# Router tail of the MoE layer: per-expert token counts given another PSUM bank, and the first expert's row index moved ahead of the gate weights

A Trainium2 kernel in raw Bass, reviewed for correctness before it was run.

## The reference

~~~python
import jax
import jax.numpy as jnp
from jax import lax
import numpy as np
D_MODEL = 1024
BATCH = 1
SEQ = 128
DEPTH = 2
DEC_BATCH = 1
DEC_SEQ = 256
PAST_LEN = 128
GRID_W = 64
HEAD_DIM = 64
ROPE_BASE = 10000.0
QBLOCK = 128
A_HEADS = 8
A_KV_HEADS = 2
WINDOW = 128
B_HEADS = 8
B_DK = 64
B_DV = 64
RET_CHUNK = 128
C_HEADS = 16
NB_ROWS = 8
NB_COLS = 16
D_FF = 2816
N_EXPERTS = 8
TOP_K = 2
D_FF_EXPERT = 2816
N_EVEN = (DEPTH + 1) // 2
N_ODD = DEPTH // 2
EPS = 1e-6
NEG = -1e30
A_Q = A_HEADS * HEAD_DIM
A_KV = A_KV_HEADS * HEAD_DIM
B_QK = B_HEADS * B_DK
B_V = B_HEADS * B_DV
IN_EVEN = A_Q + 2 * A_KV + 2 * B_QK + 2 * B_V
MIX_EVEN = A_Q + B_V
C_W = C_HEADS * HEAD_DIM
kernel_name = 'hybrid_diffusion_prefix_step'
def _rmsnorm(x, g):
    xf = x.astype(jnp.float32)
    y = xf * lax.rsqrt(jnp.mean(xf * xf, axis=-1, keepdims=True) + EPS)
    return (y * g.astype(jnp.float32)).astype(x.dtype)
def _adaln(cvec, w, b):
    m = (jax.nn.silu(cvec) @ w + b).reshape(-1, 1, 6 * D_MODEL)
    return jnp.split(m, 6, axis=-1)
def _modulate(h, shift, scale):
    return h * (1 + scale) + shift
def _rotate_half(x, ang):
    f = ang.shape[-1]
    xf = x.astype(jnp.float32)
    x1, x2 = xf[..., :f], xf[..., f:]
    cos = jnp.cos(ang)[:, None, :]
    sin = jnp.sin(ang)[:, None, :]
    return jnp.concatenate([x1 * cos - x2 * sin, x1 * sin + x2 * cos], axis=-1).astype(x.dtype)
def _rope2d(x):
    T = x.shape[1]
    half = HEAD_DIM // 2
    nf = half // 2
    t = jnp.arange(T)
    row = (t // GRID_W).astype(jnp.float32)
    col = (t % GRID_W).astype(jnp.float32)
    inv = ROPE_BASE ** (-jnp.arange(nf, dtype=jnp.float32) / nf)
    return jnp.concatenate([_rotate_half(x[..., :half], row[:, None] * inv),
                            _rotate_half(x[..., half:], col[:, None] * inv)], axis=-1)
def _softmax_sink(s, sink):
    if sink is None:
        return jax.nn.softmax(s, axis=-1)
    col = jnp.broadcast_to(sink, s.shape[:-1] + (1,))
    return jax.nn.softmax(jnp.concatenate([col, s], axis=-1), axis=-1)[..., 1:]
def _context_attention(q, k, v, sink):
    B, L, H, d = q.shape
    G = k.shape[2]
    rep = H // G
    nb = L // QBLOCK
    qb = q.reshape(B, nb, QBLOCK, G, rep, d).transpose(1, 0, 2, 3, 4, 5)
    sink_b = None if sink is None else sink.astype(jnp.float32).reshape(1, G, rep, 1, 1)
    def block(qblk):
        s = jnp.einsum('bqgrd,bkgd->bgrqk', qblk, k, preferred_element_type=jnp.float32) * d ** -0.5
        p = _softmax_sink(s, sink_b)
        return jnp.einsum('bgrqk,bkgd->bqgrd', p.astype(v.dtype), v)
    o = lax.map(block, qb)
    return o.transpose(1, 0, 2, 3, 4, 5).reshape(B, L, H * d)
def _window_attention(q, k, v, ck, cv, sink):
    B, T, H, d = q.shape
    G = k.shape[2]
    rep = H // G
    nb = T // QBLOCK
    Lc = ck.shape[1]
    def band(x):
        xp = jnp.pad(x, ((0, 0), (QBLOCK, QBLOCK), (0, 0), (0, 0))).reshape(B, nb + 2, QBLOCK, G, d)
        return jnp.concatenate([xp[:, :-2], xp[:, 1:-1], xp[:, 2:]], axis=2)
    kb, vb = band(k), band(v)
    qb = q.reshape(B, nb, QBLOCK, G, rep, d)
    scale = d ** -0.5
    s_loc = jnp.einsum('bnqgrd,bnkgd->bngrqk', qb, kb, preferred_element_type=jnp.float32) * scale
    s_ctx = jnp.einsum('bnqgrd,bkgd->bngrqk', qb, ck, preferred_element_type=jnp.float32) * scale
    n = jnp.arange(nb)[:, None, None]
    qpos = n * QBLOCK + jnp.arange(QBLOCK)[None, :, None]
    kpos = n * QBLOCK - QBLOCK + jnp.arange(3 * QBLOCK)[None, None, :]
    mask = (jnp.abs(kpos - qpos) <= WINDOW) & (kpos >= 0) & (kpos < T)
    s_loc = jnp.where(mask[None, :, None, None], s_loc, NEG)
    sink_b = sink.astype(jnp.float32).reshape(1, 1, G, rep, 1, 1)
    p = _softmax_sink(jnp.concatenate([s_ctx, s_loc], axis=-1), sink_b).astype(v.dtype)
    o = (jnp.einsum('bngrqk,bkgd->bnqgrd', p[..., :Lc], cv)
         + jnp.einsum('bngrqk,bnkgd->bnqgrd', p[..., Lc:], vb))
    return o.reshape(B, T, H * d)
def _retention_scan(q, k, v, log_g, s0):
    B, H, T, dk = q.shape
    dv = v.shape[-1]
    C = RET_CHUNK
    n = T // C
    idx = jnp.arange(C, dtype=jnp.float32)
    lg = log_g[:, None]
    q_dec = jnp.exp(lg * (idx + 1.0))[:, :, None]
    k_dec = jnp.exp(lg * (C - 1.0 - idx))[:, :, None]
    diff = idx[:, None] - idx[None, :]
    dmask = jnp.where(diff >= 0, jnp.exp(log_g[:, None, None] * jnp.maximum(diff, 0.0)), 0.0)
    chunk_dec = jnp.exp(log_g * C)[:, None, None]
    def chunks(x):
        return x.reshape(B, H, n, C, x.shape[-1]).transpose(2, 0, 1, 3, 4)
    def step(S, inp):
        qc, kc, vc = inp
        att = jnp.einsum('bhqd,bhkd->bhqk', qc, kc) * dmask
        o = jnp.einsum('bhqk,bhkv->bhqv', att, vc) + jnp.einsum('bhqd,bhdv->bhqv', qc * q_dec, S)
        S = S * chunk_dec + jnp.einsum('bhkd,bhkv->bhdv', kc * k_dec, vc)
        return S, o
    S, o = lax.scan(step, s0, (chunks(q), chunks(k), chunks(v)))
    return o.transpose(1, 2, 0, 3, 4).reshape(B, H, T, dv), S
def _retention_branch(qr, kr, vr, gr, lg_f, lg_b, s0f, s0b):
    B, L, _ = qr.shape
    def heads(x, dh):
        return x.reshape(B, L, B_HEADS, dh).transpose(0, 2, 1, 3).astype(jnp.float32)
    q = heads(qr, B_DK)
    k = heads(kr, B_DK) * B_DK ** -0.5
    v = heads(vr, B_DV)
    lf = jax.nn.log_sigmoid(lg_f.astype(jnp.float32))
    lb = jax.nn.log_sigmoid(lg_b.astype(jnp.float32))
    of, sf = _retention_scan(q, k, v, lf, s0f.astype(jnp.float32))
    ob, sb = _retention_scan(q[:, :, ::-1], k[:, :, ::-1], v[:, :, ::-1], lb, s0b.astype(jnp.float32))
    o = of + ob[:, :, ::-1]
    mu = jnp.mean(o, axis=-1, keepdims=True)
    var = jnp.mean(jnp.square(o - mu), axis=-1, keepdims=True)
    o = (o - mu) * lax.rsqrt(var + EPS)
    o = o.transpose(0, 2, 1, 3).reshape(B, L, B_V).astype(gr.dtype)
    return jax.nn.silu(gr) * o, sf.astype(qr.dtype), sb.astype(qr.dtype)
def _even_project(h, w_in):
    B, L, _ = h.shape
    sizes = [A_Q, A_KV, A_KV, B_QK, B_QK, B_V, B_V]
    offs = [int(o) for o in np.cumsum(sizes)[:-1]]
    qa, ka, va, qr, kr, vr, gr = jnp.split(h @ w_in, offs, axis=-1)
    qa = qa.reshape(B, L, A_HEADS, HEAD_DIM)
    ka = ka.reshape(B, L, A_KV_HEADS, HEAD_DIM)
    va = va.reshape(B, L, A_KV_HEADS, HEAD_DIM)
    return qa, ka, va, qr, kr, vr, gr
def _even_mixer_context(h, w_in, w_out, sink, lg_f, lg_b):
    B = h.shape[0]
    qa, ka, va, qr, kr, vr, gr = _even_project(h, w_in)
    oa = _context_attention(qa, ka, va, sink)
    zero = jnp.zeros((B, B_HEADS, B_DK, B_DV), jnp.float32)
    orr, sf, sb = _retention_branch(qr, kr, vr, gr, lg_f, lg_b, zero, zero)
    out = jnp.concatenate([oa, orr], axis=-1) @ w_out
    return out, ka, va, sf, sb
def _even_mixer_latent(h, ck, cv, s0f, s0b, w_in, w_out, sink, lg_f, lg_b):
    qa, ka, va, qr, kr, vr, gr = _even_project(h, w_in)
    oa = _window_attention(_rope2d(qa), _rope2d(ka), va, ck, cv, sink)
    orr, _, _ = _retention_branch(qr, kr, vr, gr, lg_f, lg_b, s0f, s0b)
    return jnp.concatenate([oa, orr], axis=-1) @ w_out
def _odd_project(h, w_qkv):
    B, L, _ = h.shape
    q, k, v = jnp.split(h @ w_qkv, 3, axis=-1)
    shp = (B, L, C_HEADS, HEAD_DIM)
    return q.reshape(shp), k.reshape(shp), v.reshape(shp)
def _odd_mixer_context(h, w_qkv, w_out):
    q, k, v = _odd_project(h, w_qkv)
    return _context_attention(q, k, v, None) @ w_out, k, v
def _neighborhood_attention(q, k, v, ck, cv, rpb):
    B, T, H, d = q.shape
    R = T // GRID_W
    WR = min(NB_ROWS, R)
    Lc = ck.shape[1]
    r = jnp.arange(R)
    krow = jnp.clip(r - WR // 2, 0, R - WR)[:, None] + jnp.arange(WR)[None, :]
    cq = jnp.arange(GRID_W)
    cstart = jnp.clip(cq - NB_COLS // 2, 0, GRID_W - NB_COLS)
    col_ok = (cq[None, :] >= cstart[:, None]) & (cq[None, :] < cstart[:, None] + NB_COLS)
    qg = q.reshape(B, R, GRID_W, H, d)
    kg = k.reshape(B, R, GRID_W, H, d)[:, krow]
    vg = v.reshape(B, R, GRID_W, H, d)[:, krow]
    scale = d ** -0.5
    s_nb = jnp.einsum('brqhd,brjkhd->brhqjk', qg, kg, preferred_element_type=jnp.float32) * scale
    dr = krow - r[:, None] + NB_ROWS - 1
    dc = jnp.clip(cq[None, :] - cq[:, None], 1 - NB_COLS, NB_COLS - 1) + NB_COLS - 1
    bias = rpb.astype(jnp.float32)[:, dr[:, None, :, None], dc[None, :, None, :]]
    s_nb = s_nb + bias.transpose(1, 0, 2, 3, 4)[None]
    s_nb = jnp.where(col_ok[:, None, :], s_nb, NEG).reshape(B, R, H, GRID_W, WR * GRID_W)
    s_ctx = jnp.einsum('brqhd,bkhd->brhqk', qg, ck, preferred_element_type=jnp.float32) * scale
    p = jax.nn.softmax(jnp.concatenate([s_ctx, s_nb], axis=-1), axis=-1).astype(v.dtype)
    p_nb = p[..., Lc:].reshape(B, R, H, GRID_W, WR, GRID_W)
    o = (jnp.einsum('brhqk,bkhd->brqhd', p[..., :Lc], cv)
         + jnp.einsum('brhqjk,brjkhd->brqhd', p_nb, vg))
    return o.reshape(B, T, H * d)
def _odd_mixer_latent(h, ck, cv, w_qkv, w_out, rpb):
    q, k, v = _odd_project(h, w_qkv)
    return _neighborhood_attention(q, k, v, ck, cv, rpb) @ w_out
def _swiglu(h, w_gu, w_down):
    g, u = jnp.split(h @ w_gu, 2, axis=-1)
    return (jax.nn.silu(g) * u) @ w_down
def _moe(h, w_router, w_gu, w_down):
    logits = jnp.einsum('bld,de->ble', h, w_router, preferred_element_type=jnp.float32)
    top_v, top_i = lax.top_k(logits, TOP_K)
    gates = jax.nn.softmax(top_v, axis=-1)
    comb = jnp.sum(jax.nn.one_hot(top_i, N_EXPERTS, dtype=jnp.float32) * gates[..., None], axis=-2)
    comb = comb.astype(h.dtype)
    out = jnp.zeros_like(h)
    for e in range(N_EXPERTS):
        out = out + comb[..., e:e + 1] * _swiglu(h, w_gu[e], w_down[e])
    return out
def setup_inputs(seed: int = 0) -> dict:
    key = jax.random.key(seed)
    ks = jax.random.split(key, 32)
    def nrm(i, shape, scale):
        return jax.random.normal(ks[i], shape, jnp.float32) * scale
    D = D_MODEL
    base = jnp.asarray(np.log(2.0 ** (5 + np.arange(B_HEADS)) - 1.0), jnp.float32)
    return {
        'x_prompt': nrm(0, (BATCH, SEQ, D), 1.0),
        'x_sample': nrm(1, (DEC_BATCH, DEC_SEQ, D), 1.0),
        'cache_a_k': nrm(2, (DEC_BATCH, N_EVEN, PAST_LEN, A_KV_HEADS, HEAD_DIM), 1.0),
        'cache_a_v': nrm(3, (DEC_BATCH, N_EVEN, PAST_LEN, A_KV_HEADS, HEAD_DIM), 1.0),
        'state_ret_fwd': nrm(4, (DEC_BATCH, N_EVEN, B_HEADS, B_DK, B_DV), 1.0),
        'state_ret_bwd': nrm(5, (DEC_BATCH, N_EVEN, B_HEADS, B_DK, B_DV), 1.0),
        'cache_c_k': nrm(6, (DEC_BATCH, N_ODD, PAST_LEN, C_HEADS, HEAD_DIM), 1.0),
        'cache_c_v': nrm(7, (DEC_BATCH, N_ODD, PAST_LEN, C_HEADS, HEAD_DIM), 1.0),
        'c': nrm(8, (DEC_BATCH, D), 1.0),
        'c_ctx': nrm(9, (D,), 1.0),
        'mod_w': nrm(10, (DEPTH, D, 6 * D), D ** -0.5),
        'mod_b': nrm(11, (DEPTH, 6 * D), 0.02),
        'norm1_g': 1.0 + nrm(12, (DEPTH, D), 0.02),
        'norm2_g': 1.0 + nrm(13, (DEPTH, D), 0.02),
        'final_g': 1.0 + nrm(14, (D,), 0.02),
        'ev_w_in': nrm(15, (N_EVEN, D, IN_EVEN), D ** -0.5),
        'ev_w_out': nrm(16, (N_EVEN, MIX_EVEN, D), MIX_EVEN ** -0.5),
        'ev_sink': nrm(17, (N_EVEN, A_HEADS), 0.5),
        'ev_ret_logit_fwd': base + nrm(18, (N_EVEN, B_HEADS), 0.1),
        'ev_ret_logit_bwd': base + nrm(19, (N_EVEN, B_HEADS), 0.1),
        'ev_ffn_w_gu': nrm(20, (N_EVEN, D, 2 * D_FF), D ** -0.5),
        'ev_ffn_w_down': nrm(21, (N_EVEN, D_FF, D), D_FF ** -0.5),
        'od_w_qkv': nrm(22, (N_ODD, D, 3 * C_W), D ** -0.5),
        'od_w_out': nrm(23, (N_ODD, C_W, D), C_W ** -0.5),
        'od_rpb': nrm(24, (N_ODD, C_HEADS, 2 * NB_ROWS - 1, 2 * NB_COLS - 1), 0.1),
        'od_w_router': nrm(25, (N_ODD, D, N_EXPERTS), D ** -0.5),
        'od_moe_w_gu': nrm(26, (N_ODD, N_EXPERTS, D, 2 * D_FF_EXPERT), D ** -0.5),
        'od_moe_w_down': nrm(27, (N_ODD, N_EXPERTS, D_FF_EXPERT, D), D_FF_EXPERT ** -0.5),
    }
def reference(x_prompt, x_sample, cache_a_k, cache_a_v, state_ret_fwd, state_ret_bwd, cache_c_k, cache_c_v,
              c, c_ctx, mod_w, mod_b, norm1_g, norm2_g, final_g, ev_w_in, ev_w_out, ev_sink,
              ev_ret_logit_fwd, ev_ret_logit_bwd, ev_ffn_w_gu, ev_ffn_w_down, od_w_qkv, od_w_out, od_rpb,
              od_w_router, od_moe_w_gu, od_moe_w_down):
    xp, xs = x_prompt, x_sample
    a_k, a_v, r_f, r_b, c_k, c_v = [], [], [], [], [], []
    for i in range(DEPTH):
        j = i // 2
        mp = _adaln(c_ctx, mod_w[i], mod_b[i])
        ms = _adaln(c, mod_w[i], mod_b[i])
        hp = _modulate(_rmsnorm(xp, norm1_g[i]), mp[0], mp[1])
        hs = _modulate(_rmsnorm(xs, norm1_g[i]), ms[0], ms[1])
        if i % 2 == 0:
            op, ka, va, sf, sb = _even_mixer_context(hp, ev_w_in[j], ev_w_out[j], ev_sink[j],
                                                     ev_ret_logit_fwd[j], ev_ret_logit_bwd[j])
            os_ = _even_mixer_latent(hs, cache_a_k[:, j], cache_a_v[:, j], state_ret_fwd[:, j],
                                     state_ret_bwd[:, j], ev_w_in[j], ev_w_out[j], ev_sink[j],
                                     ev_ret_logit_fwd[j], ev_ret_logit_bwd[j])
            a_k.append(ka)
            a_v.append(va)
            r_f.append(sf)
            r_b.append(sb)
        else:
            op, kc, vc = _odd_mixer_context(hp, od_w_qkv[j], od_w_out[j])
            os_ = _odd_mixer_latent(hs, cache_c_k[:, j], cache_c_v[:, j], od_w_qkv[j], od_w_out[j], od_rpb[j])
            c_k.append(kc)
            c_v.append(vc)
        xp = xp + mp[2] * op
        xs = xs + ms[2] * os_
        hp = _modulate(_rmsnorm(xp, norm2_g[i]), mp[3], mp[4])
        hs = _modulate(_rmsnorm(xs, norm2_g[i]), ms[3], ms[4])
        if i % 2 == 0:
            fp = _swiglu(hp, ev_ffn_w_gu[j], ev_ffn_w_down[j])
            fs = _swiglu(hs, ev_ffn_w_gu[j], ev_ffn_w_down[j])
        else:
            fp = _moe(hp, od_w_router[j], od_moe_w_gu[j], od_moe_w_down[j])
            fs = _moe(hs, od_w_router[j], od_moe_w_gu[j], od_moe_w_down[j])
        xp = xp + mp[5] * fp
        xs = xs + ms[5] * fs
    y_prompt = _rmsnorm(xp, final_g)
    y_sample = _rmsnorm(xs, final_g)
    new_a_k = jnp.stack(a_k, axis=1)
    new_a_v = jnp.stack(a_v, axis=1)
    new_ret_fwd = jnp.stack(r_f, axis=1)
    new_ret_bwd = jnp.stack(r_b, axis=1)
    new_c_k = jnp.stack(c_k, axis=1)
    new_c_v = jnp.stack(c_v, axis=1)
    return (y_prompt, y_sample, new_a_k, new_a_v, new_ret_fwd, new_ret_bwd, new_c_k, new_c_v)
_drawn_inputs = setup_inputs
def setup_inputs(seed=0):
    import zlib
    import numpy as np
    out = dict(_drawn_inputs(seed))
    spreads = {}
    factors = {'final_g': 7.888, 'ev_sink': 8.0, 'od_rpb': 3.055}
    for name, (base, spread) in spreads.items():
        noise = np.random.default_rng([zlib.crc32(name.encode()), seed]).standard_normal(out[name].shape)
        drawn = base * np.exp(spread * noise) if base else spread * noise
        out[name] = jnp.asarray(drawn.astype(out[name].dtype))
    for name, factor in factors.items():
        out[name] = (out[name] * factor).astype(out[name].dtype)
    return out
~~~

## The kernel before

This version passed the check below.

Parts that the change does not touch are left out, as marked.

~~~python
from contextlib import ExitStack
import numpy as np
import concourse.bass as bass
from concourse import mybir
F32 = mybir.dt.float32
F32R = mybir.dt.float32r
I32 = mybir.dt.int32
U32 = mybir.dt.uint32
ALU = mybir.AluOpType
ACT = mybir.ActivationFunctionType
AX = mybir.AxisListType.X
P = 128
D = 1024
KD = D // P
T = 3
DH = 64
GRID_W = 64
A_HEADS, A_KV_HEADS, B_HEADS, C_HEADS = 8, 2, 8, 16
A_Q, A_KV, B_W = A_HEADS * DH, A_KV_HEADS * DH, B_HEADS * DH
NB_ROWS, NB_COLS = 8, 16
C_W = C_HEADS * DH
IN_EVEN = A_Q + 2 * A_KV + 4 * B_W
O_QA, O_KA, O_VA = 0, A_Q, A_Q + A_KV
O_QR = O_VA + A_KV
O_KR, O_VR, O_GR = O_QR + B_W, O_QR + 2 * B_W, O_QR + 3 * B_W
FF = 2816
E = 8
EPS = 1e-6
NEG = -1e30
SCALE = DH ** -0.5
RAW = 6
HL = 3
BLK = 1024
SB = 4
FS = 512
NS = -(-FF // FS)
FF_PH = []
# ... lines 38 to 42 left out
GB = FF_PH[-1][2] + FF_PH[-1][3]
DB = FF // P
EB = GB + DB
RM = 11
OV = 32
CAP = P + OV
XT = 2
FAR = 1 << 20
MODS, MOD_PER, MOD_FROM = 12, 2, 4
IN_COLUMNS = [0, 1, 3, 4, 6, 7, 9, 10]
IN_ROWS = [_q for _q in range(MODS) if _q not in IN_COLUMNS]
IN_BLOCKS = IN_EVEN * KD // BLK
B_OUT0 = IN_BLOCKS
B_FFN = B_OUT0 + 2 * SB
B_QKV = B_FFN + EB
B_OUT1 = B_QKV + 6 * SB
B_MOE = B_OUT1 + 2 * SB
MOD_AFTER = {}
for _j in range(2 * KD, 6 * KD):
    MOD_AFTER.setdefault(MOD_FROM + (_j - 2 * KD) // MOD_PER, []).append(_j)
SEQ = [("m", _j) for _j in range(2 * KD)] + [("w", _b) for _b in range(HL)]
# ... lines 64 to 70 left out
POS = {_x: _p for _p, _x in enumerate(SEQ)}
assert len(POS) == MODS * KD + B_MOE
MOD_IN_ATT = {3 + _i: 7 * KD + _i for _i in range(2 * KD)}
assert EB % RM == 0 and T * P - CAP <= XT * P
assert IN_EVEN % 512 == 256 and EB % RAW == 0 and EB % HL == 0
PADW = 127
DR = 7
GATE_AT = 3
CONSTS = {}
_at = 0
for _name, _n in (("ident", P), ("ones", P), ("before", P), ("slots", CAP), ("experts", E), ("orow", E), ("tok", T), ("sel", 6 * P),
                  ("ropec", 2 * DH), ("ropes", 2 * DH), ("mask0", 2 * 3 * P), ("ahead", P), ("behind", P),
                  ("is_ahead", P), ("is_behind", P), ("decay_at", 2 * P), ("kcol", 2), ("cmask", GRID_W)):
    CONSTS[_name] = (_at, _n)
    _at += _n
NCONST = _at
def constants():
# ... lines 88 to 92 left out
    put("ident", np.eye(P))
    put("ones", np.ones((P, P)))
    put("before", i[:, None] < i[None, :])
    put("slots", np.tile(np.arange(CAP), (P, 1)))
    put("experts", np.tile(np.arange(E), (P, 1)))
    put("tok", (np.arange(T)[None, :] * P + i[:, None]) - FAR)
    put("orow", np.tile(np.arange(E) * OV - P - FAR, (P, 1)))
# ... lines 100 to 120 left out
    put("decay_at", np.tile(np.concatenate([i + 1, P - i]), (P, 1)))
# ... lines 122 to 128 left out
def build(nc, a, outs):
# ... lines 130 to 133 left out
    mods = nc.dram_tensor("mods_scratch", [MODS, P, 2 * P], F32).ap()
    over = nc.dram_tensor("over_scratch", [E * OV, D], F32).ap()
    rows = nc.dram_tensor("rows_scratch", [T * P, D], F32).ap()
    padded = nc.dram_tensor("rpb_scratch", [C_HEADS * DR, PADW], F32).ap()
    with ExitStack() as ctx:
        def sem(name):
            return ctx.enter_context(nc.semaphore(name))
# ... lines 141 to 149 left out
        first = ctx.enter_context(nc.sbuf_tensor("first", [P, 16], F32))
# ... lines 151 to 169 left out
        posm = sb("posm", [P, T, E + 1])
        counts = sb("counts", [1, E + 1], I32)
        gk = sb("gk", [P, 2, T])
        orow = sb("orow", [P, 2, T], U32)
# ... lines 174 to 213 left out
        m2 = sb("m2", [P, T, E])
        msk = sb("msk", [P, T, E])
        rt = sb("rt", [P, 8, T])
        om = sb("om", [P, 2, T, E])
# ... lines 218 to 257 left out
        SS = sb("SS", [P, 2, 4, DH])
# ... lines 259 to 278 left out
        cm = sb("cm", [P, GRID_W])
        assert max(ff_top, top0, top[0], moe_top) <= nc.sbuf_usable_end, (ff_top, top0, top[0], nc.sbuf_usable_end)
        ps = ctx.enter_context(nc.psum_tensor("ps", [P, 8, 512], F32))
        def cst(name):
            o, n = CONSTS[name]
            base = CONSTS["ropec"][0]
            return keep[:, o:o + n] if o < base else more[:, o - base:o - base + n]
        ident = cst("ident")
        w_loaded = [sem(f"w_loaded{i}") for i in range(RAW)]
        hi_done = sem("hi_done")
# ... lines 289 to 414 left out
        pos_ps = sem("pos_ps")
        routed = sem("routed")
        acc_z = sem("acc_z")
        oh_v = sem("oh_v")
# ... lines 419 to 491 left out
        IN_CH = chunks(range(IN_BLOCKS), IN_EVEN)
        QKV_CH = chunks(range(B_QKV, B_OUT1), 3 * C_W)
        OUT_CH = [chunks(range(B_OUT0, B_FFN), D), chunks(range(B_OUT1, B_MOE), D)]
        def mod_bank(q):
            return 6 + q % 2 if q < 6 else 4 if q < 9 else 6
        MOD_DONE = {b: js[-1] // KD for b, js in MOD_AFTER.items() if js[-1] % KD == KD - 1}
        TURN_LO = [0, 8, 14, 22, 30, 36, 44]
        TURN_HI = [0, 16, 22, 38, 54, 60, 76]
        TURN_OF = (0, 2, 3, 5)
        X_BANK = ((2, 0, 1), (3, 4, 5))
        X_ORDER = [(0, 0), (0, 1), (1, 0), (1, 1), (2, 0), (3, 0), (2, 1), (3, 1)] + \
                  [(k, c) for k in range(4, KD) for c in range(2)]
        X_TILE0 = 1 + X_ORDER.index((3, 0))
        X_READY = [1 + max(X_ORDER.index((k, c)) for c in range(2)) for k in range(KD)]
# ... lines 506 to 510 left out
        BEFORE = [sum(p % RAW == s for p in range(len(SEQ))) * 16 for s in range(RAW)]
        G_END = {ph[2] + ph[3]: ph[0] for ph in FF_PH if ph[1] == 0}
        U_END = {ph[2] + ph[3]: ph[0] for ph in FF_PH if ph[1] == 1}
        TURN = {ph[2] + ph[3] - 1: ph[0] - 1 for ph in FF_PH if ph[1] == 0 and ph[0]}
# ... lines 515 to 518 left out
        WIDTH = {ph[0]: ph[5] for ph in FF_PH}
        Y_LAST = 1
        SCATTER = {b: i for i, b in enumerate((4, 6, 8, 13, 15, 17))}
        OVER_AT = 1
        OH_TURN = GB + 1
        ONE_HOT = GB + 2
        INDEX = GB + 5
        GATHER = {GB + 13: 0, GB + 15: 1}
        GROUPS = {n: min(4, n // P) for n in WIDTH.values()}
        GN_ROOT = 12
        GM_DONE = [0, T * len(IN_CH)]
# ... lines 530 to 576 left out
        def _(pool):
# ... lines 578 to 587 left out
            pool.dma_start(x[:, 1:3, :], tiles_of(x_sample[0])).then_inc(x_in, 16)
            o1 = CONSTS["ones"][0]
            pool.wait_ge(mr_z, 1)
            for q in range(3):
# ... lines 592 to 625 left out
            def norm_mods(n):
                rows_of = [(64, 3 * n + 2)]
                if n == 1:
                    rows_of += [(66, 2)]
                pool.wait_ge(mod_out, 16 * (1 + max(IN_ROWS.index(q) for _, q in rows_of)))
                for row, q in rows_of:
                    pool.dma_start(mrow[row:row + 2, :].rearrange("p (j n) -> p j n", j=4),
# ... lines 633 to 709 left out
            pool.wait_ge(yo_out, 64 * E)
            pool.wait_ge(routed, 2)
            for c in range(2):
                for t in range(T):
# ... lines 714 to 722 left out
        def _(pe):
# ... lines 724 to 857 left out
            def attention(lay):
# ... lines 859 to 907 left out
                N = 6 * npair
# ... lines 909 to 1036 left out
            def index():
                for w, c in ((P, 0), (OV, 1)):
                    for m in range(T):
                        mm = nc.tensor.matmul(ps[0:w, 6, c:c + 1], oh[:, m, P * c:P * c + w], cst("tok")[:, m:m + 1],
                                              start=(m == 0), stop=(m == T - 1))
                return mm
# ... lines 1043 to 1064 left out
            def scatter_last(e, i, within=True):
# ... lines 1066 to 1069 left out
                if isinstance(e, int) or i > 1:
                    pe.wait_ge(sc_v, e * 6 + max(i - 1, 0))
                scatter(i // 2, i % 2).then_inc(sc_ps, 1)
            def expert(e, more):
# ... lines 1074 to 1212 left out
            turn_columns((0, 1), ((6, 0), (7, 0)))
            dense(IN_CH, 0, turn=0)
            retention()
            pe.wait_ge(rope_done, 2)
            pe.wait_ge(kdup_v, 4)
            pe.wait_ge(kv_in, 64)
            attention(0)
            pe.wait_ge(at_done, 12)
            pe.wait_ge(mod_ev, 9)
            turn_columns((3, 4, 6, 7), ((6, 0), (6, 2 * P), (7, 0), (7, 2 * P)))
            turn_in(1, lambda t, k: proj0[:, t, P * k:P * (k + 1)] if k < 4 else
                    proj0[:, t, O_QR + P * (k - 4):O_QR + P * (k - 3)], lambda t: pe.wait_ge(mix_done, t + 1))
            pe.wait_ge(tin_lo, TURN_LO[2])
            dense(OUT_CH[0], None, after=gate_first)
            mod_all(9)
            turn_x(1)
            feed(T, B_FFN, 2)
            mod_all(10)
            turn_x(2)
            dense(QKV_CH, GM_DONE[1], 4, lambda: prep(1, 0),
                  lambda b: gate_early(2) if b == B_QKV + GATE_AT - 1 else None, turn=3)
            pe.wait_ge(gm_ev, GM_DONE[1] + T * len(QKV_CH) - 4)
            attention(1)
            pe.wait_ge(at_done, 36)
            turn_columns((9, 10), ((7, 0), (7, 2 * P)))
            turn_in(4, lambda t, k: proj1[:, t, P * k:P * (k + 1)], lambda t: None)
            mod_all(11)
            pe.wait_ge(tin_lo, TURN_LO[5])
            dense(OUT_CH[1], None)
            turn_x(3)
            pe.wait_ge(wr_v, 2)
            for k in range(KD):
                pe.wait_ge(tin_lo, TURN_LO[5] + k + 1)
                mm = mm3(ps[0:E, 6, 0:T * P], wr_hi[:, k, :], wr_lo[:, k, :], hT_hi[:, k, :], hT_lo[:, k, :],
                         k == 0, k == KD - 1)
            mm.then_inc(lo_ps, 1)
            pe.wait_ge(tin_hi, TURN_HI[6])
            rows_back(0)
            pe.wait_ge(lgt_v, 1)
            for t in range(T):
                mm = nc.tensor.transpose(ps[:, 7, t * E:(t + 1) * E], lgT[:, t * P:(t + 1) * P], ident[0:E, 0:E])
            mm.then_inc(lo_ps, 1)
            for t in range(1, T):
                rows_back(t)
            pe.wait_ge(rt_v, 2)
            pe.wait_ge(back_ev, T)
            for t in range(T):
                for m in range(t + 1):
                    mm = nc.tensor.matmul(ps[:, 3 + t, 0:E], cst("before") if m == t else cst("ones"), msk[:, m, :],
                                          start=(m == 0), stop=(m == t))
            for m in range(T):
                mm = nc.tensor.matmul(ps[:, 6, 0:E], cst("ones"), msk[:, m, :], start=(m == 0), stop=(m == T - 1))
            mm.then_inc(pos_ps, 1)
            pe.wait_ge(routed, 1)
            pe.wait_ge(oh_v, 1)
            index().then_inc(gi_ps, 1)
            gate_early(3, 2)
            pe.wait_ge(gi_v, 1)
            pe.wait_ge(hg_in, 16)
            for half in range(2):
                gather(half).then_inc(ga_ps, 1)
            pe.wait_ge(gate_ev, 5)
            with nc.Fori(0, E, engines=(mybir.EngineType.PE,), hint_back_edge=True) as e:
                n_tok = pe.value_load(counts[0:1, bass.ds(e, 1)], min_val=0, max_val=T * P)
                with pe.If(n_tok < P + 1):
                    expert(e, False)
                with pe.Else():
                    expert(e, True)
            for i in range(6):
                scatter_last(E, i, within=False)
            pe.wait_ge(sc_v, E * 6 + 6)
            most = pe.value_load(counts[0:1, E:E + 1], min_val=0, max_val=T * P)
            with pe.If(most < CAP + 1):
                pe.nop()
            with pe.Else():
                with pe.Fori(0, E) as e:
                    pe.wait_ge(x_scv, e * (6 * XT) + 1)
                    pe.sem_inc(x_go, 1)
                    n_tok = pe.value_load(counts[0:1, bass.ds(e, 1)], min_val=0, max_val=T * P)
                    with pe.If(n_tok < CAP + 1):
                        for s, n in ((x_ga, 2), (x_ot, 1), (x_pe, EB), (x_ft, NS), (x_sc, 6)):
                            pe.sem_inc(s, XT * n)
                    with pe.Else():
                        with pe.Fori(0, XT) as p:
                            extra(e, p)
                    pe.nop()
        @block.scalar
        def _(act):
            chain = Chain(act, ach)
            def norm_stats(n):
                nc.scalar.activation(st[:, 16 + n:17 + n], first[:, 5:6], ACT.Sqrt)
                for t in range(T):
                    if n == 0 and t == 0:
                        act.wait_ge(x_in, 32)
                    elif n in (1, 2, 3):
                        act.wait_ge(x_upd, 6 * n - 4 + 2 * t if n == 2 else 6 * n - 2 + t)
                    elif n == 4:
                        act.wait_ge(x_upd, 18 + t + 1)
                    nc.scalar.activation(h[:, t, :], x[:, t, :], ACT.Square, accum_out=st[:, t:t + 1]).then_inc(nsq, 1)
                act.wait_ge(nms, n + 1)
                nc.scalar.activation(st[:, 6:9], st[:, 3:6], ACT.Sqrt).then_inc(nsd, 1)
            def split_rows(n):
                act.wait_ge(keep_in, 64)
                act.wait_ge(m_in, (112, 144, 176)[n - 1])
                nc.scalar.activation(sel_r[:, :], cst("sel"), ACT.Copy)
                nc.scalar.activation(mr_hi[:, :], mrow[:, :], ACT.Copy).then_inc(mr_h, 1)
            def turn_in(n):
                for t in range(T):
# ... lines 1321 to 1377 left out
            def tables(c):
# ... lines 1379 to 1384 left out
                if 1 <= c <= 2:
                    for hd in range(4 * (c - 1), 4 * c):
                        nc.scalar.activation(dm[:, hd, :], cst("ahead"), ACT.Exp, scale=logd[:, 1, hd:hd + 1])
                        nc.scalar.activation(dm2[:, hd, :], cst("behind"), ACT.Exp, scale=logd[:, 2, hd:hd + 1])
                if c == 2:
                    nc.scalar.activation(cdec[:, :, :], logd[:, 0, :].rearrange("p (a b) -> p a b", a=2), ACT.Exp,
                                         scale=float(P))
                    nc.scalar.activation(kdec[:, :, :], kdec[:, :, :], ACT.Exp).then_inc(tb_a, 1)
                if c == 3:
                    for d in range(2):
                        for i in range(4):
                            ins = nc.scalar.activation(dq[:, d, i, :], cst("decay_at")[:, d * P:(d + 1) * P], ACT.Exp,
                                                       scale=logd[:, 0, 4 * d + i:4 * d + i + 1])
                    ins.then_inc(tb_a, 1)
# ... lines 1399 to 1408 left out
            def attention(lay):
# ... lines 1410 to 1426 left out
                N = 6 * npair
# ... lines 1428 to 1613 left out
            while ahead_moe[0] < HL:
                moe_hi(act, ahead_moe[0])
                ahead_moe[0] += 1
            act.wait_ge(routed, 1)
            gate_early(3, 2)
            for half in range(2):
# ... lines 1620 to 1623 left out
            take_y(E)
            most = act.value_load(counts[0:1, E:E + 1], min_val=0, max_val=T * P)
            with act.If(most < CAP + 1):
                act.nop()
            with act.Else():
                with act.Fori(0, E) as e:
                    act.wait_ge(x_scv, e * (6 * XT) + 1)
                    act.sem_inc(x_go, 1)
                    n_tok = act.value_load(counts[0:1, bass.ds(e, 1)], min_val=0, max_val=T * P)
                    with act.If(n_tok < CAP + 1):
                        for s, n in ((x_ghi, 2), (x_otv, 1), (x_hi, EB), (x_sg, NS), (x_fhi, NS), (x_yhi, 1)):
# ... lines 1635 to 1644 left out
        def _(dve):
# ... lines 1646 to 1716 left out
            def tables(c):
                if c == 0:
                    dve.wait_ge(lg_in, 160)
                    dve.wait_ge(kv_in, 64)
                    nc.vector.scalar_tensor_tensor(out=lgt[:, :, :], in0=lg[:, :, :], scalar=-1.0, in1=lg[:, :, :],
                                                   op0=ALU.mult, op1=ALU.max).then_inc(tb_v, 1)
                    chain(nc.vector.tensor_scalar(logd[:, :, :], lg[:, :, :], 0.0, None, ALU.min))
                if c == 1:
                    dve.wait_ge(tb_a, 1)
                    chain(nc.vector.tensor_tensor(logd[:, :, :], logd[:, :, :], lgt[:, :, :], ALU.subtract))
                    for d in range(2):
                        ins = nc.vector.tensor_scalar(kdec[:, d, :], logd[:, 1 + d, :], cst("kcol")[:, d:d + 1], None,
                                                      ALU.mult)
                    ins.then_inc(tb_v, 1)
# ... lines 1731 to 1746 left out
            def both_decays(h0, h1):
                def over_heads(name):
                    return cst(name).unsqueeze(1).to_broadcast([P, h1 - h0, P])
                chain(nc.vector.tensor_tensor(dm[:, h0:h1, :], dm[:, h0:h1, :], over_heads("is_ahead"), ALU.mult))
                chain(nc.vector.tensor_tensor(dm2[:, h0:h1, :], dm2[:, h0:h1, :], over_heads("is_behind"), ALU.mult))
                chain(nc.vector.tensor_tensor(dm[:, h0:h1, :], dm[:, h0:h1, :], dm2[:, h0:h1, :], ALU.add))
            def rotary(t):
                dve.wait_ge(gm_ev, 2 * T)
                nh = (A_Q + A_KV) // DH
                v = proj0[:, t, 0:nh * DH].rearrange("p (n d) -> p n d", d=DH)
                cos = cst("ropec").rearrange("p (t d) -> p t d", t=2)[:, t - 1].unsqueeze(1).to_broadcast([P, nh, DH])
                chain(nc.vector.tensor_tensor(rot[:, 0, :].rearrange("p (n d) -> p n d", d=DH), v, cos, ALU.mult))
                v4 = proj0[:, t, 0:nh * DH].rearrange("p (n a b) -> p n a b", a=4, b=DH // 4)
                r4 = rot[:, 1, :].rearrange("p (n a b) -> p n a b", a=4, b=DH // 4)
                s4 = cst("ropes").rearrange("p (t a b) -> p t a b", t=2, a=4)[:, t - 1]
                for q in range(2):
                    sn = s4[:, q::2, :].unsqueeze(1).to_broadcast([P, nh, 2, DH // 4])
# ... lines 1764 to 1772 left out
            def attention(lay):
                npair, u0, m0 = (4, 0, 0) if lay == 0 else (8, 24, 12)
                proj = proj0 if lay == 0 else proj1
                def scaled(n):
# ... lines 1777 to 1785 left out
                    else:
                        if lay == 1 and t == 1 and u == 0:
                            dve.wait_ge(bm_ok, i + 1)
                        mask = cst("mask0").rearrange("p (t n) -> p t n", t=2)[:, t - 1] if lay == 0 else \
                            bm[:, i % 2, t - 1, u, :]
                        nc.vector.scalar_tensor_tensor(out=s_sc[:, g % 2, :], in0=ps[:, g % 2, 0:w], scalar=SCALE,
                                                       in1=mask, op0=ALU.mult, op1=ALU.add).then_inc(at_sc, 1)
                    dve.wait_ge(at_sc, g + 1)
                    ins = nc.vector.reduce_max(a_neg[:, m % 3, u:u + 1], s_sc[:, g % 2, 0:w], AX, negate=True)
                    if lay == 0:
                        chain(ins)
# ... lines 1797 to 1817 left out
                N = 6 * npair
# ... lines 1819 to 1827 left out
            def retention():
# ... lines 1829 to 1859 left out
                for t in range(T):
                    chain(nc.vector.tensor_reduce(gst[:, 0, t, :], heads(ps[:, 5 + t, :]), AX, ALU.add))
                    chain(nc.vector.tensor_scalar(gst[:, 0, t, :], gst[:, 0, t, :], 1.0 / DH, None, ALU.mult))
                    mean = gst[:, 0, t, :].unsqueeze(2).to_broadcast([P, 8, DH])
# ... lines 1864 to 1866 left out
            def group_norm(n):
# ... lines 1868 to 1871 left out
                elif n < 2 * T:
                    dve.wait_ge(gn_q, n - T + 1)
                    nc.vector.tensor_reduce(gst[:, 1, n - T, :], heads(gn2[:, n - T, :]), AX, ALU.add).then_inc(gn_q, 1)
                elif n == 2 * T:
                    dve.wait_ge(gn_q, 2 * T)
# ... lines 1877 to 1908 left out
            def one_hot(e):
                for m in range(T):
                    ins = nc.vector.tensor_scalar(oh[:, m, :], cst("slots"), posm[:, m, e:e + 1], None, ALU.is_equal)
                ins.then_inc(oh_v, 1)
            def row_index(e):
                if e:
                    dve.wait_ge(hgo_in, 16 * e)
# ... lines 1916 to 1933 left out
            def expert(e):
# ... lines 1935 to 1938 left out
                for b in range(EB):
# ... lines 1940 to 1960 left out
                    if b == INDEX:
                        row_index(e + 1)
                    if b in GATHER:
                        gathered(GATHER[b], e * 2 + 3 + GATHER[b])
                conv((e + 1) * EB + HL)
            def extra(e, p):
# ... lines 1967 to 1969 left out
                for m in range(T):
                    ins = nc.vector.tensor_scalar(oh[:, m, 0:P], cst("slots")[:, 0:P], xpos[:, m:m + 1], None, ALU.is_equal)
                ins.then_inc(x_oh, 1)
                dve.wait_ge(x_oh, at(1, 1))
                nc.vector.tensor_scalar(xpos[:, :], xpos[:, :], -1.0 * P, None, ALU.add).then_inc(x_xp, 1)
                def conv(b):
                    dve.wait_ge(x_hi, at(EB, b + 1))
                    nc.vector.tensor_tensor(wlo[:, b % HL, :], rawb[:, b % RAW, :], whi[:, b % HL, :].bitcast(F32),
                                            ALU.subtract).then_inc(x_lo, 1)
                for half in range(2):
                    dve.wait_ge(x_ghi, at(2, half + 1))
                    sl = (slice(None), slice(4 * half, 4 * half + 4), slice(None))
                    nc.vector.tensor_tensor(eT_lo[sl], ps[:, 6 + half, :].rearrange("p (k n) -> p k n", n=P),
                                            eT_hi[sl].bitcast(F32), ALU.subtract).then_inc(x_glo, 1)
                for s, g, j0, nb, o, n in FF_PH:
                    for b in range(j0, j0 + nb):
                        conv(b)
                    if g:
                        dve.wait_ge(x_pe, at(EB, j0 + nb + HL))
                        dve.wait_ge(x_sg, at(NS, s + 1))
                        nc.vector.tensor_tensor(eg[:, 0:n], eg[:, 0:n], ps[:, 1, 0:n], ALU.mult).then_inc(x_gu, 1)
                        dve.wait_ge(x_fhi, at(NS, s + 1))
                        nc.vector.tensor_tensor(eF_lo[:, 4 * s:4 * s + n // P, :],
                                                ps[:, 6, 0:n].rearrange("p (c m) -> p c m", m=P),
                                                eF_hi[:, 4 * s:4 * s + n // P, :].bitcast(F32), ALU.subtract).then_inc(x_flo, 1)
                for b in range(GB, EB):
                    conv(b)
                dve.wait_ge(x_yhi, at(1, 1))
                nc.vector.tensor_tensor(y_lo_t[:, :], ps[:, 4:6, :].rearrange("p a n -> p (a n)"),
                                        y_hi_t[:, :].bitcast(F32), ALU.subtract).then_inc(x_ylo, 1)
                for i in range(6):
                    m, half = i // 2, i % 2
                    cols = slice(512 * half, 512 * (half + 1))
                    dve.wait_ge(x_sc, at(6, i + 1))
                    nc.vector.scalar_tensor_tensor(out=acc[:, m, cols], in0=ps[:, 6 + half, :],
                                                   scalar=comb[:, m, bass.ds(e + 1, 1)], in1=acc[:, m, cols],
                                                   op0=ALU.mult, op1=ALU.add).then_inc(x_scv, 1)
            def route():
                dve.wait_ge(lo_ps, 1)
                nc.vector.tensor_copy(lgT[:, :], ps[0:E, 6, 0:T * P]).then_inc(lgt_v, 1)
                dve.wait_ge(lo_ps, 2)
                chain(nc.vector.tensor_copy(logits[:, :, :], ps[:, 7, 0:T * E].rearrange("p (t e) -> p t e", e=E)))
                for t in range(T):
                    chain(nc.vector.max(best[:, t, :], logits[:, t, :]))
                    chain(nc.vector.max_index(best_i[:, t, :], best[:, t, :], logits[:, t, :]))
                chain(nc.vector.tensor_copy(best_f[:, :, :], best_i[:, :, :]))
                nc.vector.tensor_tensor(rt[:, 0, :], best[:, :, 1], best[:, :, 0], ALU.subtract).then_inc(rt_v, 1)
                for t in range(T):
                    chain(nc.vector.tensor_scalar(m1[:, t, :], cst("experts"), best_f[:, t, 0:1], None, ALU.is_equal))
                    chain(nc.vector.tensor_scalar(m2[:, t, :], cst("experts"), best_f[:, t, 1:2], None, ALU.is_equal))
                nc.vector.tensor_tensor(msk[:, :, :], m1[:, :, :], m2[:, :, :], ALU.add).then_inc(rt_v, 1)
                dve.wait_ge(pos_ps, 1)
                dve.wait_ge(rt_v, 2)
                for t in range(T):
                    chain(nc.vector.scalar_tensor_tensor(out=posm[:, t, 0:E], in0=ps[:, 3 + t, 0:E], scalar=1.0,
                                                         in1=msk[:, t, :], op0=ALU.add, op1=ALU.mult))
                chain(nc.vector.tensor_scalar(posm[:, :, :], posm[:, :, :], -1.0, None, ALU.add))
            def weigh():
                chain(nc.vector.tensor_copy(counts[:, 0:E], ps[0:1, 6, 0:E]))
                chain(nc.vector.tensor_reduce(counts[:, E:E + 1], ps[0:1, 6, 0:E], AX, ALU.max))
                chain(nc.vector.memset(ohT[:, :].bitcast(F32), 0.0))
                nc.vector.memset(first[:, 1:2], 0.0).then_inc(routed, 1)
                dve.wait_ge(rt_a, 1)
                chain(nc.vector.tensor_scalar(rt[:, 2, :], rt[:, 1, :], 1.0, None, ALU.add))
                chain(nc.vector.reciprocal(rt[:, 3, :], rt[:, 2, :]))
                chain(nc.vector.tensor_tensor(rt[:, 4, :], rt[:, 1, :], rt[:, 3, :], ALU.mult))
                chain(nc.vector.tensor_copy(om[:, 0, :, :], m1[:, :, :]))
                chain(nc.vector.tensor_copy(om[:, 1, :, :], m2[:, :, :]))
                for t in range(T):
                    chain(nc.vector.tensor_scalar(m1[:, t, :], m1[:, t, :], rt[:, 3, t:t + 1], None, ALU.mult))
                    chain(nc.vector.scalar_tensor_tensor(out=comb[:, t, 1:], in0=m2[:, t, :], scalar=rt[:, 4, t:t + 1],
                                                         in1=m1[:, t, :], op0=ALU.mult, op1=ALU.add))
                nc.vector.memset(comb[:, :, 0:1], 0.0)
            def over_rows():
                pos = posm[:, :, 0:E]
                orow_of = cst("orow").unsqueeze(1).to_broadcast([P, T, E])
                chain(nc.vector.tensor_scalar(ow[:, :, :], pos, P - 0.5, None, ALU.is_gt))
                chain(nc.vector.scalar_tensor_tensor(out=ow[:, :, :], in0=pos, scalar=CAP - 0.5, in1=ow[:, :, :],
                                                     op0=ALU.is_lt, op1=ALU.mult))
                for c in range(2):
                    chain(nc.vector.tensor_tensor(om[:, c, :, :], om[:, c, :, :], ow[:, :, :], ALU.mult))
                    chain(nc.vector.tensor_reduce(orf[:, c, :], om[:, c, :, :], AX, ALU.add))
                    chain(nc.vector.tensor_tensor(gk[:, c, :], rt[:, 3 + c, :], orf[:, c, :], ALU.mult))
                chain(nc.vector.tensor_tensor(ow[:, :, :], pos, orow_of, ALU.add))
                for c in range(2):
                    chain(nc.vector.tensor_tensor(om[:, c, :, :], om[:, c, :, :], ow[:, :, :], ALU.mult))
                    chain(nc.vector.tensor_reduce(orf[:, c, :], om[:, c, :, :], AX, ALU.add))
                nc.vector.tensor_scalar(orow[:, :, :], orf[:, :, :], 1.0 * FAR, None, ALU.add).then_inc(routed, 1)
            nc.vector.memset(mrow[:, :], 0.0).then_inc(mr_z, 1)
            nc.vector.memset(first[:, 0:1], 0.0).then_inc(lo_done, RAW)
            nc.vector.memset(first[:, 1:2], 0.0).then_inc(pe_used, HL)
            nc.vector.memset(first[:, 4:5], 0.0).then_inc(yo_ev, 1)
            nc.vector.memset(first[:, 9:10], 0.0).then_inc(m_free, RM)
            nc.vector.memset(first[:, 6:7], 0.0).then_inc(x_lo, RAW)
            nc.vector.memset(first[:, 8:9], 0.0).then_inc(x_scv, 1)
            nc.vector.memset(first[:, 7:8], 0.0).then_inc(x_pe, HL)
            chain(nc.vector.memset(first[:, 5:6], 1.0))
            nc.vector.memset(csz[:, :, :], 0.0).then_inc(cs_zero, 1)
            dve.wait_ge(col_ps, 1)
            chain(nc.vector.tensor_copy(bT[:, :], ps[:, 5, 0:P]))
            for q in (1, 4, 7, 10):
                ins = nc.vector.tensor_scalar(bT[:, KD * q:KD * (q + 1)], bT[:, KD * q:KD * (q + 1)], 1.0, None, ALU.add)
            ins.then_inc(col_v, 1)
            scaled_rows(0)
            ahead = Ahead(dve, conv_lo, 0)
            dve.wait_ge(col_ps, 2)
            dve.wait_ge(col_v, 1)
            condition(0, ((6, 0), (7, 0)))
            ahead.to(1)
            columns(0, lambda k: ahead.to({1: 2, 4: 3}.get(k, 0)))
            dense(IN_CH, tables, limit=B_OUT0)
            retention()
            attention(0)
            turn_in(1)
            dve.wait_ge(col_ps, 3)
            condition(1, ((6, 0), (6, 2 * P)))
            condition(2, ((7, 0), (7, 2 * P)))
            split_rows(1)
            dve.wait_ge(mod_out, 16 * 3)
            dense(OUT_CH[0], n=0)
            scaled_rows(1)
            columns(2)
            dve.wait_ge(stored, 16 * 6)
            feed(T, lambda end: ahead.to(min(B_FFN + end, B_MOE)))
            split_rows(2)
            ahead.to(B_QKV + HL - 1)
            dve.wait_ge(gate_ev, 3)
            for t in range(T):
                for half in range(2):
                    dve.wait_ge(pe_used, B_FFN + EB + HL)
                    add_to_x(t, slice(512 * half, 512 * (half + 1)), ps[:, 2 * t + half, :])
            ahead.to(B_QKV + HL)
            scaled_rows(2)
            columns(3)
            dense(QKV_CH, hold=True)
            attention(1)
            turn_in(4)
            dve.wait_ge(col_ps, 4)
            condition(3, ((7, 0), (7, 2 * P)))
            split_rows(3)
            dve.wait_ge(mod_out, 16 * len(IN_ROWS))
            dense(OUT_CH[1], n=2)
            nc.vector.memset(posm[:, :, E:], 0.0)
            dve.wait_ge(wr_v, 1)
            nc.vector.tensor_tensor(wr_lo[:, :, :], wr[:, :, :], wr_hi[:, :, :].bitcast(F32), ALU.subtract).then_inc(wr_v, 1)
            scaled_rows(3)
            columns(5)
            route()
            one_hot(0)
            weigh()
            row_index(0)
            ahead_moe = [0]
            while ahead_moe[0] < HL:
                moe_lo(dve, ahead_moe[0])
                ahead_moe[0] += 1
            for half in range(2):
                gathered(half, half + 1)
            over_rows()
            dve.wait_ge(acc_z, 1)
            for e in range(E):
                expert(e)
            split_y(E)
            for i in range(6):
                scattered(E, i)
            most = dve.value_load(counts[0:1, E:E + 1], min_val=0, max_val=T * P)
            with dve.If(most < CAP + 1):
                dve.nop()
            with dve.Else():
                with dve.Fori(0, E) as e:
                    dve.wait_ge(x_go, e * 2 + 2)
                    n_tok = dve.value_load(counts[0:1, bass.ds(e, 1)], min_val=0, max_val=T * P)
                    with dve.If(n_tok < CAP + 1):
                        for s, n in ((x_oh, 1), (x_xp, 1), (x_glo, 2), (x_lo, EB), (x_gu, NS), (x_flo, NS), (x_ylo, 1), (x_scv, 6)):
                            dve.sem_inc(s, XT * n)
                        dve.sem_inc(x_xp, 1)
                    with dve.Else():
                        nc.vector.tensor_scalar(xpos[:, :], posm[:, :, bass.ds(e, 1)].rearrange("p t o -> p (t o)"), -1.0 * CAP,
                                                None, ALU.add).then_inc(x_xp, 1)
                        with dve.Fori(0, XT) as p:
                            extra(e, p)
                    dve.nop()
            dve.wait_ge(gate_ev, 5)
            dve.wait_ge(sc_v, E * 6 + 6)
            dve.wait_ge(oy_in, 16 * 6)
            for t in range(T):
                for c in range(2):
                    chain(nc.vector.scalar_tensor_tensor(out=acc[:, t, :], in0=oy[:, c, t, :], scalar=gk[:, c, t:t + 1],
                                                         in1=acc[:, t, :], op0=ALU.mult, op1=ALU.add))
                chain(nc.vector.tensor_tensor(acc[:, t, :], acc[:, t, :], gate[:, min(t, 1), :], ALU.mult))
                nc.vector.tensor_tensor(x[:, t, :], x[:, t, :], acc[:, t, :], ALU.add).then_inc(x_upd, 1)
            last_norm()
_INS = ['x_prompt', 'x_sample', 'cache_a_k', 'cache_a_v', 'state_ret_fwd', 'state_ret_bwd', 'cache_c_k',
        'cache_c_v', 'c', 'c_ctx', 'mod_w', 'mod_b', 'norm1_g', 'norm2_g', 'final_g', 'ev_w_in', 'ev_w_out',
        'ev_sink', 'ev_ret_logit_fwd', 'ev_ret_logit_bwd', 'ev_ffn_w_gu', 'ev_ffn_w_down', 'od_w_qkv',
        'od_w_out', 'od_rpb', 'od_w_router', 'od_moe_w_gu', 'od_moe_w_down']
_OUTS = [(1, 128, 1024), (1, 256, 1024), (1, 1, 128, 2, 64), (1, 1, 128, 2, 64), (1, 1, 8, 64, 64),
         (1, 1, 8, 64, 64), (1, 1, 128, 16, 64), (1, 1, 128, 16, 64)]
def kernel(**inputs):
    import concourse.bacc as _bacc
    from concourse.bass_utils import run_bass_kernel_spmd as _run
    nc = _bacc.Bacc("TRN2", target_bir_lowering=False, num_devices=1)
    arrays, args = {}, []
# ... lines 2172 to 2175 left out
    for name, a in arrays.items():
        args.append(nc.dram_tensor(name, a.shape, mybir.dt.from_np(a.dtype), kind="ExternalInput").ap())
    outs = [nc.dram_tensor(f"out_{i}", shape, F32, kind="ExternalOutput").ap() for i, shape in enumerate(_OUTS)]
# ... lines 2179 to 2182 left out
~~~

## The change

The change shortens the path from routing to the first expert's token gather. The per-expert counts move from PSUM bank 6 to bank 7, so the index matmuls into bank 6 can start once the one-hot is ready, without waiting for the Vector engine to read the counts. On the Vector engine the old `weigh` is split: `count` publishes the counts and `routed`, `row_index(0)` follows at once, and the gate-weight arithmetic that needs the Scalar engine's result comes last. The gather DMA for expert 0 can then be issued earlier, behind the remaining router work.

~~~diff
--- before.py
+++ after.py
@@ -1260,13 +1260,13 @@
                 for m in range(t + 1):
                     mm = nc.tensor.matmul(ps[:, 3 + t, 0:E], cst("before") if m == t else cst("ones"), msk[:, m, :],
                                           start=(m == 0), stop=(m == t))
             for m in range(T):
-                mm = nc.tensor.matmul(ps[:, 6, 0:E], cst("ones"), msk[:, m, :], start=(m == 0), stop=(m == T - 1))
+                mm = nc.tensor.matmul(ps[:, 7, 0:E], cst("ones"), msk[:, m, :], start=(m == 0), stop=(m == T - 1))
             mm.then_inc(pos_ps, 1)
-            pe.wait_ge(routed, 1)
             pe.wait_ge(oh_v, 1)
             index().then_inc(gi_ps, 1)
+            pe.wait_ge(routed, 1)
             gate_early(3, 2)
             pe.wait_ge(gi_v, 1)
             pe.wait_ge(hg_in, 16)
             for half in range(2):
@@ -2023,13 +2023,14 @@
                 for t in range(T):
                     chain(nc.vector.scalar_tensor_tensor(out=posm[:, t, 0:E], in0=ps[:, 3 + t, 0:E], scalar=1.0,
                                                          in1=msk[:, t, :], op0=ALU.add, op1=ALU.mult))
                 chain(nc.vector.tensor_scalar(posm[:, :, :], posm[:, :, :], -1.0, None, ALU.add))
-            def weigh():
-                chain(nc.vector.tensor_copy(counts[:, 0:E], ps[0:1, 6, 0:E]))
-                chain(nc.vector.tensor_reduce(counts[:, E:E + 1], ps[0:1, 6, 0:E], AX, ALU.max))
+            def count():
+                chain(nc.vector.tensor_copy(counts[:, 0:E], ps[0:1, 7, 0:E]))
+                chain(nc.vector.tensor_reduce(counts[:, E:E + 1], ps[0:1, 7, 0:E], AX, ALU.max))
                 chain(nc.vector.memset(ohT[:, :].bitcast(F32), 0.0))
                 nc.vector.memset(first[:, 1:2], 0.0).then_inc(routed, 1)
+            def weigh():
                 dve.wait_ge(rt_a, 1)
                 chain(nc.vector.tensor_scalar(rt[:, 2, :], rt[:, 1, :], 1.0, None, ALU.add))
                 chain(nc.vector.reciprocal(rt[:, 3, :], rt[:, 2, :]))
                 chain(nc.vector.tensor_tensor(rt[:, 4, :], rt[:, 1, :], rt[:, 3, :], ALU.mult))
@@ -2115,10 +2116,11 @@
             scaled_rows(3)
             columns(5)
             route()
             one_hot(0)
+            count()
+            row_index(0)
             weigh()
-            row_index(0)
             ahead_moe = [0]
             while ahead_moe[0] < HL:
                 moe_lo(dve, ahead_moe[0])
                 ahead_moe[0] += 1
~~~

## The check

The check is the build for the chip, then a run in the instruction-level simulator with its race detector on. The run must end, and the outputs must be finite and agree with the reference within bounds. The ways it can end:

A. it passes
B. a data race: two accesses to the same memory (SBUF, PSUM or DRAM) that nothing orders, a PSUM bank conflict among them
C. a semaphore race: a wait that different increments can meet, or an increment or clear that is not ordered with a wait and can change what the wait sees
D. deadlock or hang: instructions wait on each other for ever, whether the build finds the cycle, the simulator stops, or the run times out
E. NaN or inf turns up in an output or on the way
F. wrong values: finite, but they differ from the reference by more than the check allows
G. a read of memory that was never written or still holds another tile's data, or an access out of bounds
H. the build refuses the kernel: no space, an operand or instruction that the hardware rules do not allow, or a check of the builder such as low-precision accumulation
I. the chip stops the program with an error

## The review, before the run

**Bank 7, new home of the counts.** Its previous contents are the transposed logits, written by PE into `ps[:, 7, t * E:(t + 1) * E]`. The Vector engine reads them once, in the chained copy to `logits`. PE writes the counts only after `pe.wait_ge(rt_v, 2)`. The second `rt_v` increment is the `msk` add, which follows that chained copy on the same engine, so the old read is finished.

The counts close with `mm.then_inc(pos_ps, 1)`. `route()` waits for `pos_ps` before `count()` runs, so the new read is ordered after the write.

The next writer of bank 7 that can be inferred is `gather(1)`, since `extra` reads gathered halves from `ps[:, 6 + half, :]`. PE reaches it only after `pe.wait_ge(routed, 1)`. `routed` is raised after both count reads, each of which is chained. If the hidden `gate_early(3, 2)` touches bank 7, it also sits behind the moved wait.

**Bank 6, index output.** It held `ps[0:E, 6, 0:T * P]`, read by the copy to `lgT`. PE waited `lgt_v` 1 before the transposes, so that read is done. The counts no longer live there, so dropping the `routed` wait before `index()` removes a dependency that no longer exists.

`row_index(0)` must read after `gi_ps`, and `pe.wait_ge(gi_v, 1)` still stands before `gather(0)` overwrites the bank. While PE writes bank 6, the Vector engine may read bank 7. The Trainium skill's "PSUM — Partial Sum Buffer" puts collisions at one bank and quadrant, so two banks are safe.

**Banks 3, 4 and 5.** The position sums are read in `route()` by chained instructions before `one_hot(0)`. Any use of these banks by `gate_early` comes after `routed`, as before.

**Accumulation flags.** The count group has `start=(m == 0)` and three matmuls over columns 0 to 7. Per the same skill page, the first matmul clears the written bits of the whole bank over the quadrants it covers. No other group is open in bank 7. The two index groups in bank 6 run one after the other, as before.

**Semaphore counts.**
- `oh_v`: `one_hot(0)` gives 1 and PE waits for 1.
- `routed`: `count()` gives 1 and `over_rows()` gives 2. PE and ACT wait for 1, Pool for 2. Each value still has the same Vector-engine source in the same order.
- `gi_ps` and `gi_v`: one increment each before the expert loop, unchanged in number.
- `rt_a`: the wait only moved later on the Vector engine.

**Deadlock.** PE `index()` needs only `oh_v`. The Vector engine raises that before `count()` and before `row_index(0)` waits for `gi_ps`. `count()` has no wait of its own except its chain. ACT supplies `rt_a` after `rt_v`, and did so earlier without needing `row_index`. No cycle appears.

**SBUF.**
- `counts` and the zeroed `ohT` are complete before `routed`, which PE waits for before its `value_load`.
- `weigh` uses `rt`, `m1`, `m2`, `om` and `comb`; nothing visible in `row_index` needs them.
- The unchained `memset(comb[:, :, 0:1])` is followed by the chains of `over_rows()` before `expert(0)` reads `comb`.
- `oh` is rewritten only after `row_index(0)` has waited for the index matmuls.

**Numerics.** The same integer sums come from the same 0/1 operands; only the bank differs. Both readers were moved to bank 7 together.

**Least trusted place.** `gi_v` used to imply that the Vector engine had passed `rt_a`, and it no longer does. The hidden Pool gather could have leaned on that for the `rows` scratch, or for an SBUF overlay under its destination. PE's waits on `tin_hi`, `back_ev` and `rt_v` 2 still precede `pos_ps`, so the rows evacuation stays ordered before `gi_v`. The router tensors appear as plain `sb` allocations. A DRAM gather would normally wait for the store itself. The lines shown support no race.

Chances: A 91%, B 4%, C 1%, D 1%, E 0.5%, F 1.5%, G 0.5%, H 0.3%, I 0.2%.

Forecast: A

## The result

The version passed the check. It also gave the right result on a Trainium2 chip.

## An earlier try

An earlier version of this change failed with a data race:

~~~text
PsumBankConflict: PSUM bank conflict (core 0): PE WRITE(ps) and the earlier DVE READ(ps) both use PSUM bank 6, partitions 0-31, and nothing orders them: the earlier instruction is DVE instruction #694 and engine PE is only synchronized with DVE instructions through #693. Two engines may not access one 2048-byte PSUM bank within the same 32-partition quadrant at the same time, reads included and whether or not their bytes overlap (here partitions 0-0 on DVE and 0-127 on PE): the bank is one single-ported RAM per partition and the hardware does not arbitrate. On trn2 the NEFF runs to completion and NRT reports TRAINIUM_NC_ERROR_TYPE_PSUM_COLLISION (NRT_EXEC_COMPLETED_WITH_ERR, code 1004), a colliding read can return corrupted data and a colliding Activation or DVE write is mostly dropped; measured for every pairing of a PE write, an Activation read or write and a DVE read or write in one block, clean across quadrants and across banks. Order the two with a semaphore wait, or put them on different banks. (neuron-cc's scheduler fences such pairs, in a pass concourse does not run; Tile serializes the accesses to each PSUM bank.)
[cut]
~~~

From that version to this one:

~~~diff
--- before.py
+++ after.py
@@ -1255,19 +1255,19 @@
             for t in range(1, T):
                 rows_back(t)
             pe.wait_ge(rt_v, 2)
             pe.wait_ge(back_ev, T)
             for t in range(T):
                 for m in range(t + 1):
                     mm = nc.tensor.matmul(ps[:, 3 + t, 0:E], cst("before") if m == t else cst("ones"), msk[:, m, :],
                                           start=(m == 0), stop=(m == t))
             for m in range(T):
-                mm = nc.tensor.matmul(ps[:, 6, P:P + E], cst("ones"), msk[:, m, :], start=(m == 0), stop=(m == T - 1))
+                mm = nc.tensor.matmul(ps[:, 7, 0:E], cst("ones"), msk[:, m, :], start=(m == 0), stop=(m == T - 1))
             mm.then_inc(pos_ps, 1)
             pe.wait_ge(oh_v, 1)
             index().then_inc(gi_ps, 1)
             pe.wait_ge(routed, 1)
             gate_early(3, 2)
             pe.wait_ge(gi_v, 1)
             pe.wait_ge(hg_in, 16)
             for half in range(2):
                 gather(half).then_inc(ga_ps, 1)
@@ -2019,20 +2019,20 @@
                     chain(nc.vector.tensor_scalar(m2[:, t, :], cst("experts"), best_f[:, t, 1:2], None, ALU.is_equal))
                 nc.vector.tensor_tensor(msk[:, :, :], m1[:, :, :], m2[:, :, :], ALU.add).then_inc(rt_v, 1)
                 dve.wait_ge(pos_ps, 1)
                 dve.wait_ge(rt_v, 2)
                 for t in range(T):
                     chain(nc.vector.scalar_tensor_tensor(out=posm[:, t, 0:E], in0=ps[:, 3 + t, 0:E], scalar=1.0,
                                                          in1=msk[:, t, :], op0=ALU.add, op1=ALU.mult))
                 chain(nc.vector.tensor_scalar(posm[:, :, :], posm[:, :, :], -1.0, None, ALU.add))
             def count():
-                chain(nc.vector.tensor_copy(counts[:, 0:E], ps[0:1, 6, P:P + E]))
-                chain(nc.vector.tensor_reduce(counts[:, E:E + 1], ps[0:1, 6, P:P + E], AX, ALU.max))
+                chain(nc.vector.tensor_copy(counts[:, 0:E], ps[0:1, 7, 0:E]))
+                chain(nc.vector.tensor_reduce(counts[:, E:E + 1], ps[0:1, 7, 0:E], AX, ALU.max))
                 chain(nc.vector.memset(ohT[:, :].bitcast(F32), 0.0))
                 nc.vector.memset(first[:, 1:2], 0.0).then_inc(routed, 1)
             def weigh():
                 dve.wait_ge(rt_a, 1)
                 chain(nc.vector.tensor_scalar(rt[:, 2, :], rt[:, 1, :], 1.0, None, ALU.add))
                 chain(nc.vector.reciprocal(rt[:, 3, :], rt[:, 2, :]))
                 chain(nc.vector.tensor_tensor(rt[:, 4, :], rt[:, 1, :], rt[:, 3, :], ALU.mult))
                 chain(nc.vector.tensor_copy(om[:, 0, :, :], m1[:, :, :]))
                 chain(nc.vector.tensor_copy(om[:, 1, :, :], m2[:, :, :]))
~~~

## Which parts matter

Each of these was run through the same check:

- the change without its part at lines 2119 to 2120 (from `weigh()`) of the kernel before: deadlocked ("DeadlockException: Deadlock detected! / simulate(): machine quiescent with 18 timeline(s) still parked — deadlock: /   core 0 I-10068: parked on SemWait { wait: SyncWait { sync_type: semaphore, id: 245, ant_name: Some("routed"), wait_mode: sem_ge_imm, wait_value: Some(1), wait_reg: None }, receive_overhead_ns: 4 }")

## Why

**Bank 6, index against counts.** `index()` writes `ps[0:w, 6, c:c + 1]` with w up to 128, and of the two waits that stood just before it only `pe.wait_ge(oh_v, 1)` is left there. On the Vector engine that increment comes from the end of `one_hot(0)`, before `count()`. The count reads may therefore run while the index matmuls write. This is safe because the counts are now in `ps[:, 7, 0:E]`.

The earlier try decides this point. It had the same moved `routed` wait, but kept the counts in bank 6 at columns `P:P + E`, clear of the index columns 0 and 1. It failed with "PE WRITE(ps) and the earlier DVE READ(ps) both use PSUM bank 6, partitions 0-31". The message gives partitions 0-0 on DVE, which fits the row `ps[0:1, 6, P:P + E]`, and 0-127 on PE, which fits the index matmul with w equal to P.

PE was synchronized "only" through DVE instruction #693, and the read was #694. That fits `oh_v` as the last wait PE had passed and the first count copy as the next Vector instruction. The message says the rule holds "whether or not their bytes overlap", so disjoint columns were no protection. The printed difference from that try to the passing version is the bank and the columns of one matmul line and of its two readers.

**Bank 7, before and after the counts.** The transposed logits were there first. The chained copy to `logits` precedes the second `rt_v` increment, and PE waits `pe.wait_ge(rt_v, 2)` before the count matmuls. The counts end with `mm.then_inc(pos_ps, 1)`, and `route()` waits for `pos_ps` before `count()` runs. Apart from `index()`, which writes bank 6, later PE work stands behind `pe.wait_ge(routed, 1)`, which `count()` raises after both chained reads. Moving only one reader to bank 7 would have left the other on bank 6 data that are not counts (not run).

**Who raises `routed`.** The run without the part at lines 2119 to 2120 kept the old calls: `one_hot(0)`, `weigh()`, `row_index(0)`. `count()` was then defined but never called.
- The waiter: PE runs `index()`, then reaches `pe.wait_ge(routed, 1)`, and only after that the two `gather(half)` calls. The Scalar engine also waits for `routed` 1.
- The holder: on the Vector engine the only remaining increment that is printed is at the end of `over_rows()`, after the two `gathered(...)` calls.

So PE waits for `over_rows()`. By its place and name `gathered` needs what PE gathers, though its body is left out. The run stopped with a wait on `routed`, value 1; the printed message does not name the engine.

That run shows a deadlock when `count()` is not called at all; by the waits above, it has to be called before `gathered`. It does not show that `count()` must precede `row_index(0)`. With the final PE order, the visible lines would also let `row_index(0)` go first, since `index()` no longer needs `routed`. With the old PE order the same swap would deadlock if `row_index(0)` waits for the index matmuls, as its place suggests: PE would wait for `routed` before `index()`, while the Vector engine waited in `row_index(0)` for the index. Neither was run.

**Weights after the index.** `weigh()` reads `m1` and `m2`, which `route()` made, and `rt[:, 1, :]`, for which it waits on `rt_a`. It still precedes `over_rows()`, which uses `om` and `rt`, and the expert work, of which the printed `extra` reads `comb`. The right outputs agree with this.

**Not settled.** Most of `row_index` and all of `gate_early` are left out, so their banks and operands are not known; the pass says only that the check found no fault in them. No time was shown, so whether the gather starts earlier is open.

## On a chip

This version gave the right result on a Trainium2 chip as well, so for it what stays open is chiefly other timings of the same program and other inputs. The earlier try has no chip run shown. The Trainium skill's page "PSUM — Partial Sum Buffer" says a collision raises an error at the end of the run, and that near the edge of the overlap reads can be wrong without one, so a clean chip run alone would not prove the two engines ordered.

## The review in hindsight

The forecast was right. The deciding step was to ask what the dropped `routed` wait had protected in bank 6, and to find it gone: "The counts no longer live there, so dropping the `routed` wait before `index()` removes a dependency that no longer exists." The review also checked both ends of the new bank, the logits read through `rt_v` 2 and the later writers through `routed`. The earlier try failed exactly where that first answer would have been different.

The count "`routed`: `count()` gives 1 and `over_rows()` gives 2" also stands. The run without the new calls lost the first of these and deadlocked.

The place it trusted least, the lost link from `gi_v` to `rt_a`, caused no failure. It was a real change of order, and it was fairly left as a doubt because the Pool code for this gather is not printed.

## What to carry to other kernels

When a wait is moved later or removed, list every access it ordered and ask which other line now orders each one; for PSUM, ask by bank and 32-partition quadrant rather than by column. Putting two tensors at different columns of one bank does not let two engines use them unordered. Moving one to another bank removes that conflict, but the earlier and later users of the new bank, and every reader and writer of the moved tensor, then have to be checked. When a function is split and one half carries a semaphore increment, check that this half is called before anything that depends on its waiters.
